# A change to a kernel

A Trainium2 kernel in Tile for eight cores. Each change is traced through the code before it is run; then its result is given, and at the end why.

## The inputs

From the reference program:

~~~python
D_MODEL = 1024
BATCH = 1
SEQ = 1024
DEPTH = 1
N_META = 16
CONF_DIM = D_MODEL
CONF_KERNEL = 31
SSM_EXPAND = 2
D_INNER = SSM_EXPAND * D_MODEL
SSM_HEADDIM = 64
SSM_HEADS = D_INNER // SSM_HEADDIM
SSM_GROUPS = 4
HEADS_PER_GROUP = SSM_HEADS // SSM_GROUPS
D_STATE = 128
SSM_CONV = 7
CHUNK = 128
META_PAD = CHUNK - N_META
XBC_DIM = D_INNER + 2 * SSM_GROUPS * D_STATE
D_FF = -(-8 * D_MODEL // (3 * 256)) * 256
IN_SPLITS = (CONF_DIM, CONF_DIM, D_INNER, D_INNER, SSM_GROUPS * D_STATE, SSM_GROUPS * D_STATE,
             SSM_HEADS, SSM_HEADS, D_MODEL, D_MODEL)
IN_DIM = sum(IN_SPLITS)
EPS = 1e-6
kernel_name = "gated_conformer_bissd_hybrid_block"
_first_inputs = setup_float32
_narrow_inputs = setup_float32
~~~

The reference program's inputs, by name, type and shape, before any split over the cores:

~~~text
x: bfloat16 [1, 1024, 1024]
meta_tokens: bfloat16 [16, 1024]
norm_mix: bfloat16 [1, 1024]
w_in: bfloat16 [1, 1024, 9280]
conv_dw_w: bfloat16 [1, 31, 1024]
conv_dw_b: bfloat16 [1, 1024]
conv_ln_g: bfloat16 [1, 1024]
conv_ln_b: bfloat16 [1, 1024]
conv_out_w: bfloat16 [1, 1024, 1024]
ssm_conv_w: bfloat16 [1, 7, 3072]
ssm_conv_b: bfloat16 [1, 3072]
dt_bias_f: bfloat16 [1, 32]
dt_bias_b: bfloat16 [1, 32]
a_log_f: bfloat16 [1, 32]
a_log_b: bfloat16 [1, 32]
ssm_d: bfloat16 [1, 32]
ssm_norm_w: bfloat16 [1, 2048]
ssm_out_w: bfloat16 [1, 2048, 1024]
w_o: bfloat16 [1, 1024, 1024]
norm_ffn: bfloat16 [1, 1024]
w_gate: bfloat16 [1, 1024, 2816]
w_up: bfloat16 [1, 1024, 2816]
w_down: bfloat16 [1, 2816, 1024]
norm_final: bfloat16 [1024]
~~~

## The kernel

This version passes the check below. Lines that stand in the diff are not repeated here, as marked.

~~~python
import numpy as np
import ml_dtypes
from concourse import mybir
import concourse.bass as bass
from concourse.kernels.custom_comms import mesh
AF = mybir.ActivationFunctionType
OP = mybir.AluOpType
BF = mybir.dt.bfloat16
F32 = mybir.dt.float32
ALL = ("core_a", "core_b", "hbm")
G8 = [list(range(8))]
T = 1040
NEG = -1.0e30
def input_shard_spec():
    return {
        "conv_dw_w": (None, None, ALL),
        "conv_dw_b": (None, ALL),
        "dt_bias_f": (None, ALL),
        "dt_bias_b": (None, ALL),
# ... lines 20 to 25 stand in the diff
    q = np.arange(128)[None, :]
    tri = np.concatenate([(p <= q), (p >= q), (p > q), (p < q), np.ones((128, 128)), (p == q)], axis=1).astype(np.float32)
    ident = (p == q).astype(np.float32)
    maskf = np.where(p <= q, 0.0, NEG)
    maskb = np.where(p >= q, 0.0, NEG)
    r = np.arange(128)
    onesA = np.zeros((128, 4, 128), np.float32)
    for i in range(4):
        onesA[32 * i + 12:32 * i + 24, i, :] = 1.0
    blk = np.zeros((128, 4), np.float32)
    blk[r, r // 32] = 1.0
    ind = np.zeros((128, 4), np.float32)
    ind[r, r % 4] = 1.0
    bfc = np.concatenate([ident, maskf, maskb, np.ones((128, 128)), onesA.reshape(128, 512), blk, ind], axis=1)
    return tri, bfc.astype(ml_dtypes.bfloat16)
def kernel(tc, ins, outs):
    nc = tc.nc
    V, S, P, PE = nc.vector, nc.scalar, nc.gpsimd, nc.tensor
    tri_np, bfc_np = _consts()
    tri_d = nc.inline_tensor(tri_np, name="c_tri")
    bfc_d = nc.inline_tensor(bfc_np, name="c_bf")
    pid = nc.sync.partition_id()
    grp = pid // 2
    from contextlib import ExitStack
    with ExitStack() as es:
# ... lines 51 to 113 stand in the diff
        ones = bfc[:, 384:512]
        onesA = bfc[:, 512:1024].rearrange("p (i l) -> p i l", i=4)
# ... lines 116 to 260 stand in the diff
        a4 = adt.rearrange("p c (d h) -> p c d h", d=2)
        mm(cview[:, :, 0], tri[:, 0:128], a4[:, :, 0], True, True)
        mm(cview[:, :, 1], tri[:, 128:256], a4[:, :, 1], True, True)
# ... lines 264 to 280 stand in the diff
                sv = src[:, 0:8, :].rearrange("p c (d h) -> p c d h", d=2)
                V.tensor_copy(o, sv)
                if i < 2:
                    V.tensor_tensor(sv, sv, o, OP.subtract)
        split(VL, 0, Q2[:])
        split(VR, 12, cumv)
        tl, tr = ps(BF), ps(BF)
        for j in range(4):
            PE.transpose(tl[:, j * 128:(j + 1) * 128], VL[:, 2 * j:2 * j + 2].rearrange("p c d r -> p (c d r)"), ident)
            PE.transpose(tr[:, j * 128:(j + 1) * 128], VR[:, 2 * j:2 * j + 2].rearrange("p c d r -> p (c d r)"), ident)
        for j in range(4):
            V.tensor_tensor(L4[:, j], tl[:, j * 128:(j + 1) * 128].unsqueeze(1).to_broadcast([128, 4, 128]),
# ... lines 293 to 333 stand in the diff
            return Pst[:, c + 1, 256:512]
        def rec(E, src, c, d0):
            tmp_ = rtmp[d0]
            E.tensor_tensor(tmp_[:].rearrange("p (h q) -> p h q", h=4), src.rearrange("p (h q) -> p h q", h=4),
                            dec[:, c, 4 * d0:4 * d0 + 4].unsqueeze(2).to_broadcast([128, 4, 64]), OP.mult)
            o = Pst[:, c, 256 * d0:256 * d0 + 256]
            E.tensor_tensor(o, tmp_[:], o, OP.add)
        for c in range(7):
            rec(V, SF(c), c, 0)
# ... lines 343 to 348 stand in the diff
            g = ps()
            mm(g[:, 0:128], cv[:, 2, j0:j0 + 128], cv[:, 3, j0:j0 + 128], True, True)
            gs_ = gsm[c % 2]
            S.activation(gs_[:], g[:, 0:128], AF.Copy)
            j = c // 2
            for d0, e_, msk, cc in [(0, ef, maskf, cf), (1, eb, maskb, cb)]:
                i = (c % 2) * 2 + d0
                b = ps()
                R_ = R4[:, j].rearrange("p h l -> p (h l)")
                mm(b[:], ident, msk.unsqueeze(1).to_broadcast([128, 4, 128]), True, False)
                mm(b[:], L4[:, j, i], R_, False, True)
                S.activation(e_[:], b[:].rearrange("p (h l) -> p h l", h=4), AF.Exp)
                if d0 == 1 and c == 7:
                    continue
                b = ps()
                mm(b[:], onesA[:, i], R_, True, True)
                S.activation(cc[:], b[:].rearrange("p (h l) -> p h l", h=4), AF.Exp)
                V.tensor_tensor(cc[:], cc[:], cv[:, 3, j0:j0 + 128].unsqueeze(1).to_broadcast([128, 4, 128]), OP.mult)
            V.tensor_tensor(m_[:], ef[:], eb[:], OP.add)
            V.tensor_tensor(m2[:], m_[:], gs_[:].unsqueeze(1).to_broadcast([128, 4, 128]), OP.mult)
            if c % 4 == 0:
                ypb = [ps(), ps()]
            for pr in range(2):
                for step in range(3):
                    for hh in range(2):
                        h = 2 * pr + hh
                        o = ypb[pr][64 * hh:64 * hh + 64, (c % 4) * 128:(c % 4) * 128 + 128]
                        last = 2 if c < 7 else 1
                        if step == 0:
                            mm(o, xbt[:, c, 64 * h:64 * h + 64], m2[:, h], True, False)
                        elif step == 1:
                            mm(o, SF(c)[:, 64 * h:64 * h + 64], cf[:, h], False, last == 1)
                        elif c < 7:
# ... lines 382 to 433 stand in the diff
                dd = 4 * hf + dt4
# ... lines 435 to 461 stand in the diff
                dd = 4 * hf + dt4
                for k in range(16):
# ... lines 464 to 491 stand in the diff
            bg, bu = ps(), ps()
            for k in range(8):
# ... lines 494 to 505 stand in the diff
            for hf in range(2):
                mm(dn[hf][:], h1T[:, k], wd[:, k, 512 * hf:512 * hf + 512], k == 0, k == 21)
        for hf in range(2):
            V.tensor_tensor(h3[:, 512 * hf:512 * hf + 512], dn[hf][:], h2[:, 512 * hf:512 * hf + 512], OP.add)
# ... lines 510 to 518 stand in the diff
~~~

## The check

Each version is built for the chip and then run in the instruction-level simulator with its race detector on. The run must end, and the outputs must be finite and agree with the reference within bounds. A version can fail by a data race, a semaphore race, a deadlock, NaN or inf, wrong values, a read of memory that it has not written, or a refusal by the build. The simulator fills memory that was never written with NaN and refuses most reads of bytes that still belong to an earlier tile. Tile gives a tile its slot at its first write; tiles of one tag take their slots in the order in which the code first writes them, while other ready work may be reordered; a deadlock over slots is found when the kernel is built.

## Change 1, to the kernel above

~~~diff
--- before.py
+++ after.py
@@ -20,6 +20,7 @@
         "a_log_f": (None, ALL),
         "a_log_b": (None, ALL),
         "ssm_d": (None, ALL),
+        "ssm_norm_w": (None, ALL),
     }
 def _consts():
     p = np.arange(128)[:, None]
@@ -51,63 +52,79 @@
         W = es.enter_context(tc.sbuf_pool(name="W", bufs=1))
         X = es.enter_context(tc.sbuf_pool(name="X", bufs=1))
         PS = es.enter_context(tc.psum_pool(name="PS", bufs=8))
-        top = [0]
-        def A(name, shape, dt=BF, at=None):
-            n = int(np.prod(shape[1:])) * mybir.dt.size(dt)
-            n = (n + 63) // 64 * 64
-            if at is None:
-                at = top[0]
-                top[0] += n
-            return X.tile(list(shape), dt, name=name, tag=name, offset=at)
+        class Reg:
+            def __init__(self, pool, start, end):
+                self.pool, self.p, self.end, self.start = pool, start, end, start
+            def __call__(self, name, shape, dt=BF):
+                n = int(np.prod(shape[1:])) * mybir.dt.size(dt)
+                n = (n + 31) // 32 * 32
+                at = self.p
+                self.p += n
+                assert self.p <= self.end, (name, self.p, self.end)
+                return self.pool.tile(list(shape), dt, name=name, tag=name, offset=at)
         def ps(dt=F32):
             return PS.tile([128, 512 if dt == F32 else 1024], dt, name="b", tag="b")
         def mm(out, lhsT, rhs, start, stop):
             return PE.matmul(out, lhsT, rhs, start=start, stop=stop)
         wcs = W.tile([128, 24, 1024], BF, name="wcs", tag="wcs", offset=0)
-        wo = W.tile([128, 8, 1024], BF, name="wo", tag="wo", offset=49152)
-        hnT = A("hnT", [128, 8, T])
-        wA = A("wA", [128, 8, 1288])
-        dgs = A("dgs", [128, 28, 128])
-        th = A("th", [128, 1024])
-        assert top[0] >= 45056
-        xt0 = top[0]
-        top[0] += 6144
-        junk = A("junk", [128, 1024])
-        dg0 = top[0]
-        dgc = A("dgc", [128, 31, 128])
-        raw = A("raw", [128, 4, T + 6])
-        apad = A("apad", [128, T + 16])
-        cv = A("cv", [128, 4, T])
-        sz = A("sz", [128, 2, 1024])
-        xbt = A("xbt", [128, 9, 384])
-        assert top[0] >= 90112, top[0]
-        xt = [A(f"xt{i}", [128, 1024], at=dg0 + 7936 + 2048 * i) for i in range(9)]
-        bfc = A("bfc", [128, 1032])
-        vrow = A("vrow", [128, 128])
-        vec = A("vec", [128, 128], F32)
-        st = A("st", [128, 32], F32)
-        smalls = A("smalls", [128, 64], F32)
-        vT = A("vT", [128, 8, 2, 128])
-        aR = A("aR", [128, 8, 128])
-        gR = A("gR", [128, 8, 2, 128])
-        vR = A("vR", [128, 8, 2, 128])
-        lns = A("lns", [128, 6, 128], F32)
-        half = A("half", [128, 128], F32)
-        ov0 = top[0]
-        gT = A("gT", [128, 8, 2, 128])
-        aC = A("aC", [128, 1024])
-        tri = A("tri", [128, 768], F32)
-        VL = A("VL", [128, 8, 2, 32])
-        VR = A("VR", [128, 8, 2, 32])
-        L4 = A("L4", [128, 4, 4, 128])
-        R4 = A("R4", [128, 4, 4, 128])
-        Pst = A("Pst", [128, 9, 512])
-        rtmp = [A(f"rtmp{i}", [128, 256]) for i in range(2)]
-        xw = [A(f"xw{i}", [128, 2, 4, 64], at=dg0 + 12288 + 1024 * i) for i in range(2)]
-        gsm = [A(f"gsm{i}", [128, 128], at=dg0 + 15360 + 256 * i) for i in range(2)]
-        vtmp = A("vtmp", [128, 512], at=dg0 + 14336)
-        print("SBUF X bytes", top[0], ov0)
-        sm = [[A(f"sm{i}_{k}", [128, 4, 128], at=dg0 + 1024 * (6 * i + k)) for k in range(6)] for i in range(2)]
+        RW_ = Reg(W, 49152, 65536)
+        sm = [[RW_(f"sm{i}_{k}", [128, 4, 128]) for k in range(6)] for i in range(2)]
+        xw = [RW_(f"xw{i}", [128, 2, 4, 64]) for i in range(2)]
+        R0 = Reg(X, 0, 45056)
+        hn = R0("hn", [128, 8, 8, 128])
+        hm = R0("hm", [128, 8, 16])
+        wt = {}
+        for key, w in [("dt", 8), ("gg", 128), ("gv", 128), ("xs", 256), ("B", 128), ("C", 128), ("z", 256), ("gc", 128), ("gs", 128)]:
+            wt[key] = R0("w_" + key, [128, 8, w])
+        mine = R0("mine", [128, 8, 128])
+        xm = R0("xm", [128, 1024])
+        xsc = R0("xsc", [128, 1024])
+        R1 = Reg(X, 45056, 90112)
+        dgc = R1("dgc", [128, 31, 128])
+        dgs = R1("dgs", [128, 28, 128])
+        raw0 = R1.p
+        raw = R1("raw", [128, 4, T + 6])
+        raw1 = R1.p
+        apad = R1("apad", [128, T + 16])
+        cv = R1("cv", [128, 4, T])
+        sz = R1("sz", [128, 2, 1024])
+        xbt = R1("xbt", [128, 9, 384])
+        R2 = Reg(X, 90112, 147200)
+        bfc = R2("bfc", [128, 1032])
+        vrow0 = R2("vrow0", [128, 128])
+        vrow = R2("vrow", [128, 128])
+        vec0 = R2("vec0", [128, 8], F32)
+        vec = R2("vec", [128, 128], F32)
+        st = R2("st", [128, 16], F32)
+        smalls = R2("smalls", [128, 64], F32)
+        half = R2("half", [128, 8], F32)
+        dcol_bf = R2("dcol", [128, 2])
+        dtb_bf = R2("dtb", [128, 16])
+        D = [R2(f"D{i}", [128, 9, 8], F32) for i in range(8)]
+        dec = R2("dec", [128, 9, 8], F32)
+        wst = R2("wst", [128, 9, 8], F32)
+        Q2 = R2("Q2", [128, 9, 8], F32)
+        tri = R2("tri", [128, 768], F32)
+        xown = R2("xown", [128, 1024])
+        th0 = R2.p
+        th = R2("th", [128, 1024])
+        vt0 = R2.p
+        vT = R2("vT", [128, 8, 264])
+        vt1 = R2.p
+        vR = R2("vR", [128, 8, 264])
+        aR = R2("aR", [128, 8, 128])
+        gR = R2("gR", [128, 8, 2, 128])
+        mc = R2("mc", [128, 8, 128])
+        lns = R2("lns", [128, 4, 128], F32)
+        gt0 = R2.p
+        VL = R2("VL", [128, 8, 2, 32])
+        VR = R2("VR", [128, 8, 2, 32])
+        R2.p = gt0 + 4096
+        ssd0 = R2.p
+        L4 = R2("L4", [128, 4, 4, 128])
+        R4 = R2("R4", [128, 4, 4, 128])
+        Pst = R2("Pst", [128, 9, 512])
+        ssd1 = R2.p
         ident = bfc[:, 0:128]
         maskf = bfc[:, 128:256]
         maskb = bfc[:, 256:384]
@@ -116,145 +133,136 @@
         blk = bfc[:, 1024:1028]
         ind = bfc[:, 1028:1032]
         x = ins["x"][0]
-        nc.sync.dma_start(out=bfc[:], in_=bfc_d[:, :])
         win = ins["w_in"][0].rearrange("(k p) n -> p k n", p=128)
-        NT = 9
-        xtiles = {}
-        def load_x(c):
-            t = xt[c]
-            if c == 8:
-                nc.sync.dma_start(out=t[0:16], in_=ins["meta_tokens"][:, :])
-            else:
-                nc.sync.dma_start(out=t[:], in_=x[c * 128:(c + 1) * 128, :])
-            return t
-        V.memset(smalls[:, 0:1], -0.5)
-        order = [8, 0, 1, 2, 3, 4, 5, 6, 7]
-        xts = [load_x(c) for c in order]
+        nc.sync.dma_start(out=xown[:], in_=x[bass.ds(pid * 128, 128), :])
+        nc.scalar.dma_start(out=vrow0[0:8, :], in_=ins["norm_mix"][0].rearrange("(r c) -> r c", c=128))
+        nc.scalar.dma_start(out=bfc[:], in_=bfc_d[:, :])
+        nc.sync.dma_start(out=xm[0:16], in_=ins["meta_tokens"][:, :])
+        def wl(key, o, w, off):
+            nc.sync.dma_start(out=wt[key][:, :, o:o + w], in_=win[:, :, bass.ds(off, w)])
+        wl("gg", 0, 128, pid * 128 + 1024)
+        wl("gv", 0, 128, pid * 128)
+        wl("dt", 0, 4, pid * 4 + 7168)
+        wl("dt", 4, 4, pid * 4 + 7200)
+        wl("xs", 0, 256, pid * 256 + 4096)
+        wl("B", 0, 128, grp * 128 + 6144)
+        wl("C", 0, 128, grp * 128 + 6656)
+        wl("z", 0, 256, pid * 256 + 2048)
+        wl("gc", 0, 128, pid * 128 + 7232)
+        wl("gs", 0, 128, pid * 128 + 8256)
+        nc.sync.dma_start(out=wcs[:, 0:8], in_=ins["conv_out_w"][0].rearrange("(k p) n -> p k n", p=128))
+        nc.sync.dma_start(out=wcs[:, 8:24], in_=ins["ssm_out_w"][0].rearrange("(k p) n -> p k n", p=128))
+        V.memset(half[:], -0.5)
         V.memset(vrow[:], 0.0)
-        V.memset(smalls[:, 0:1], -0.5)
+        def norm_t(t, n, dst, i):
+            ss, rr, r2 = st[:, i:i + 1], st[:, 2 + i:3 + i], st[:, 4 + i:5 + i]
+            S.activation(th[:n], t[:n], AF.Square, accum_out=ss[:n])
+            V.tensor_scalar(rr[:n], ss[:n], 1.0 / 1024, 1e-6, OP.mult, OP.add)
+            P.tensor_tensor(r2[:n], rr[:n], half[:n, 0:1], OP.pow)
+            V.tensor_scalar(xsc[:n], t[:n], r2[:n], None, OP.mult)
+            pp = ps(BF)
+            for k in range(8):
+                PE.transpose(pp[:, k * 128:k * 128 + n], xsc[:n, k * 128:(k + 1) * 128], ident[:n, :n])
+            V.tensor_tensor(dst, pp[:].rearrange("p (k t) -> p k t", k=8)[:, :, :n],
+                            vec0[:].unsqueeze(2).to_broadcast([128, 8, n]), OP.mult)
+        pt = ps(BF)
+        PE.transpose(pt[:, 0:8], vrow0[0:8, :], ident[0:8, 0:8])
+        V.tensor_copy(vec0[:], pt[:, 0:8])
+        norm_t(xown, 128, mine[:], 0)
+        mesh.tile_mesh_allgather_device(tc, hn[:].rearrange("p r k t -> p r (k t)"), mine[:].rearrange("p k t -> p (k t)"),
+                                        "R p f -> S p R f", replica_groups=G8)
+        norm_t(xm, 16, hm[:], 1)
         rows = 0
         RW = {}
-        def vload(eng, keys, src, n, view=None):
+        def vload(keys, src, n):
             nonlocal rows
-            dst = vrow[rows:rows + n, :]
-            eng.dma_start(out=dst, in_=src)
+            nc.scalar.dma_start(out=vrow[rows:rows + n, :], in_=src)
             for k_, r_ in keys:
                 RW[k_] = rows + r_
             rows += n
         sreg = nc.scalar.partition_id()
         sg2 = sreg // 2
-        Q = nc.scalar
         sw = ins["ssm_conv_w"][0]
         sbias = ins["ssm_conv_b"][0:1, :]
-        vload(Q, [("nm", 0)], ins["norm_mix"][0].rearrange("(r c) -> r c", c=128), 8)
-        vload(Q, [("dww", 0)], ins["conv_dw_w"][0], 31)
-        vload(Q, [("sw0", 0)], sw[:, bass.ds(sreg * 256, 128)], 7)
-        vload(Q, [("sw1", 0)], sw[:, bass.ds(sreg * 256 + 128, 128)], 7)
-        vload(Q, [("sw2", 0)], sw[:, bass.ds(sg2 * 128 + 2048, 128)], 7)
-        vload(Q, [("sw3", 0)], sw[:, bass.ds(sg2 * 128 + 2560, 128)], 7)
-        vload(Q, [("sb0", 0), ("sb1", 1)], sbias[0, bass.ds(sreg * 256, 256)].rearrange("(r c) -> r c", c=128), 2)
-        vload(Q, [("sb2", 0)], sbias[:, bass.ds(sg2 * 128 + 2048, 128)], 1)
-        vload(Q, [("sb3", 0)], sbias[:, bass.ds(sg2 * 128 + 2560, 128)], 1)
-        vload(Q, [("dwb", 0)], ins["conv_dw_b"][:, :], 1)
-        vload(Q, [("nf", 0)], ins["norm_ffn"][0].rearrange("(r c) -> r c", c=128), 8)
-        vload(Q, [("lg", 0)], ins["conv_ln_g"][0].rearrange("(r c) -> r c", c=128), 8)
-        vload(Q, [("lb", 0)], ins["conv_ln_b"][0].rearrange("(r c) -> r c", c=128), 8)
-        vload(Q, [("nw", 0)], ins["ssm_norm_w"][0].rearrange("(r c) -> r c", c=128), 16)
+        vload([("dww", 0)], ins["conv_dw_w"][0], 31)
+        vload([("sw0", 0)], sw[:, bass.ds(sreg * 256, 128)], 7)
+        vload([("sw1", 0)], sw[:, bass.ds(sreg * 256 + 128, 128)], 7)
+        vload([("sw2", 0)], sw[:, bass.ds(sg2 * 128 + 2048, 128)], 7)
+        vload([("sw3", 0)], sw[:, bass.ds(sg2 * 128 + 2560, 128)], 7)
+        vload([("sb0", 0), ("sb1", 1)], sbias[0, bass.ds(sreg * 256, 256)].rearrange("(r c) -> r c", c=128), 2)
+        vload([("sb2", 0)], sbias[:, bass.ds(sg2 * 128 + 2048, 128)], 1)
+        vload([("sb3", 0)], sbias[:, bass.ds(sg2 * 128 + 2560, 128)], 1)
+        vload([("dwb", 0)], ins["conv_dw_b"][:, :], 1)
+        vload([("nf", 0)], ins["norm_ffn"][0].rearrange("(r c) -> r c", c=128), 8)
+        vload([("lg", 0)], ins["conv_ln_g"][0].rearrange("(r c) -> r c", c=128), 8)
+        vload([("lb", 0)], ins["conv_ln_b"][0].rearrange("(r c) -> r c", c=128), 8)
+        vload([("nw", 0)], ins["ssm_norm_w"][0].rearrange("(r c) -> r c", c=128), 2)
         assert rows <= 128
-        pg = nc.gpsimd.partition_id()
-        dcol_bf = A("dcol", [128, 2])
-        dtb_bf = A("dtb", [128, 16])
         for i, k in enumerate(["dt_bias_f", "dt_bias_b", "a_log_f", "a_log_b"]):
-            nc.gpsimd.dma_start(out=dtb_bf[:, 4 * i:4 * i + 4], in_=ins[k][0:1, :].to_broadcast([128, 4]))
-        nc.gpsimd.dma_start(out=tri[:], in_=tri_d[:, :])
+            nc.scalar.dma_start(out=dtb_bf[:, 4 * i:4 * i + 4], in_=ins[k][0:1, :].to_broadcast([128, 4]))
+        nc.scalar.dma_start(out=tri[:], in_=tri_d[:, :])
         sd = ins["ssm_d"][:, :]
         for h in range(4):
-            nc.gpsimd.dma_start(out=dcol_bf[64 * (h % 2):64 * (h % 2) + 64, h // 2:h // 2 + 1],
+            nc.scalar.dma_start(out=dcol_bf[64 * (h % 2):64 * (h % 2) + 64, h // 2:h // 2 + 1],
                                 in_=sd[0:1, h:h + 1].to_broadcast([64, 1]))
-        OFF = dict(gv=0, gg=128, xs=256, B=512, C=640, z=768, gc=1024, gs=1152, dt=1280)
-        def wl(o, w, off):
-            nc.sync.dma_start(out=wA[:, :, o:o + w], in_=win[:, :, bass.ds(off, w)])
-        wl(OFF["gg"], 128, pid * 128 + 1024)
-        wl(OFF["gv"], 128, pid * 128)
-        wl(OFF["xs"], 256, pid * 256 + 4096)
-        wl(OFF["B"], 128, grp * 128 + 6144)
-        wl(OFF["C"], 128, grp * 128 + 6656)
-        wl(OFF["dt"], 4, pid * 4 + 7168)
-        wl(OFF["dt"] + 4, 4, pid * 4 + 7200)
-        wl(OFF["z"], 256, pid * 256 + 2048)
-        wl(OFF["gc"], 128, pid * 128 + 7232)
-        wl(OFF["gs"], 128, pid * 128 + 8256)
-        nc.sync.dma_start(out=wcs[:, 0:8], in_=ins["conv_out_w"][0].rearrange("(k p) n -> p k n", p=128))
-        nc.sync.dma_start(out=wcs[:, 8:24], in_=ins["ssm_out_w"][0].rearrange("(k p) n -> p k n", p=128))
-        nc.sync.dma_start(out=wo[:], in_=ins["w_o"][0].rearrange("(k p) n -> p k n", p=128))
         pt = ps(BF)
         PE.transpose(pt[:, 0:128], vrow[:], ident)
         V.tensor_copy(vec[:], pt[:, 0:128])
         def vc(key, j=0):
             return vec[:, RW[key] + j:RW[key] + j + 1]
-        for i, c in enumerate(order):
-            t = xts[i]
-            n = 16 if c == 8 else 128
-            ss, rr, r2 = st[:, i:i + 1], st[:, 9 + i:10 + i], st[:, 18 + i:19 + i]
-            S.activation(junk[:n], t[:n], AF.Square, accum_out=ss[:n])
-            V.tensor_scalar(rr[:n], ss[:n], 1.0 / 1024, 1e-6, OP.mult, OP.add)
-            P.tensor_tensor(r2[:n], rr[:n], smalls[:n, 0:1], OP.pow)
-            V.tensor_scalar(t[:n], t[:n], r2[:n], None, OP.mult)
-            pp = ps(BF)
-            for k in range(8):
-                PE.transpose(pp[:, k * 128:k * 128 + n], t[:n, k * 128:(k + 1) * 128], ident[:n, :n])
-            j0 = 0 if c == 8 else 16 + c * 128
-            V.tensor_tensor(hnT[:, :, j0:j0 + n], pp[:].rearrange("p (k t) -> p k t", k=8)[:, :, :n],
-                            vec[:, RW["nm"]:RW["nm"] + 8].unsqueeze(2).to_broadcast([128, 8, n]), OP.mult)
-        SEG = [(16, 512), (528, 512)]
-        def proj(o, meta):
-            outp = []
-            segs = SEG + ([(0, 16)] if meta else [])
-            for (s, n) in segs:
-                b = ps()
-                for k in range(8):
-                    mm(b[:, :n], wA[:, k, o:o + 128], hnT[:, k, s:s + n], k == 0, k == 7)
-                outp.append((b, s, n))
-            return outp
         for k in range(31):
-            e = V if k % 2 else P
-            e.tensor_scalar(dgc[:, k], ident, vc("dww", k), 0.5, OP.mult, OP.mult)
+            V.tensor_scalar(dgc[:, k], ident, vc("dww", k), 0.5, OP.mult, OP.mult)
         for i in range(4):
             for k in range(7):
-                e = V if k % 2 else P
-                e.tensor_scalar(dgs[:, i * 7 + k], ident, vc(f"sw{i}", k), None, OP.mult)
+                V.tensor_scalar(dgs[:, i * 7 + k], ident, vc(f"sw{i}", k), None, OP.mult)
         P.memset(apad[:, T:T + 16], 0.0)
         P.memset(raw[:, :, 0:3], 0.0)
         P.memset(raw[:, :, T + 3:T + 6], 0.0)
-        for (bg, s, n), (bv, _, _) in zip(proj(OFF["gg"], True), proj(OFF["gv"], True)):
+        dr, ab, dtt, lnd, adt, cumv, sufv, tmp = [z_[:] for z_ in D]
+        P.memset(dr, -60.0)
+        P.memset(VL[:], 0.0)
+        P.memset(VR[:], 0.0)
+        P.memset(VL[:, :, :, 12:24], 1.0)
+        P.memset(VR[:, :, :, 0:12], 1.0)
+        nega = smalls[:, 32:40]
+        S.activation(nega, dtb_bf[:, 8:16], AF.Exp)
+        V.tensor_scalar(nega, nega, -1.0, None, OP.mult)
+        SEG = [(16, 512), (528, 512)]
+        def proj(w, meta):
+            outp = []
+            for (s, n) in SEG + ([(0, 16)] if meta else []):
+                b = ps()
+                for k in range(8):
+                    r_ = hn[:, (s - 16) // 128:(s - 16) // 128 + 4, k, :] if n == 512 else hm[:, k, :]
+                    o_ = b[:].rearrange("p (r t) -> p r t", r=4) if n == 512 else b[:, :16]
+                    mm(o_, w[:, k, :], r_, k == 0, k == 7)
+                outp.append((b, s, n))
+            return outp
+        dps = ps()
+        for c in range(9):
+            n = 128 if c < 8 else 16
+            for k in range(8):
+                mm(dps[:n, c * 8:c * 8 + 8], hn[:, c, k, :] if c < 8 else hm[:, k, :], wt["dt"][:, k, :], k == 0, k == 7)
+        V.tensor_tensor(D[0][:, 0:8, :], dps[:, 0:64].rearrange("p (c e) -> p c e", c=8),
+                        dtb_bf[:, 0:8].unsqueeze(1).to_broadcast([128, 8, 8]), OP.add)
+        V.tensor_tensor(D[0][:16, 8, :], dps[:16, 64:72], dtb_bf[:16, 0:8], OP.add)
+        V.scalar_tensor_tensor(ab, dr, -1.0, dr, OP.mult, OP.min)
+        for (bg, s, n), (bv, _, _) in zip(proj(wt["gg"], True), proj(wt["gv"], True)):
             tt = th[:, (s - 16) % 1024:(s - 16) % 1024 + n] if n == 512 else smalls[:, 16:32]
             S.activation(tt, bg[:, :n], AF.Tanh, scale=0.5)
             V.scalar_tensor_tensor(apad[:, s:s + n], tt, 1.0, bv[:, :n], OP.add, OP.mult)
-        for i, o in enumerate([OFF["xs"], OFF["xs"] + 128, OFF["B"], OFF["C"]]):
-            for (b, s, n) in proj(o, True):
-                S.activation(raw[:, i, 3 + s:3 + s + n], b[:, :n], AF.Copy)
-        dps = ps()
-        for c in range(9):
-            n = 128 if c < 8 else 16
-            j0 = 16 + c * 128 if c < 8 else 0
-            for k in range(8):
-                mm(dps[:n, c * 8:c * 8 + 8], hnT[:, k, j0:j0 + n], wA[:, k, 1280:1288], k == 0, k == 7)
-        D = [A(f"D{i}", [128, 9, 8], F32) for i in range(8)]
-        dr, ab, dtt, lnd, adt, cumv, sufv, tmp = [z_[:] for z_ in D]
-        P.memset(dr, -60.0)
-        V.tensor_tensor(D[0][:, 0:8, :], dps[:, 0:64].rearrange("p (c e) -> p c e", c=8),
-                        dtb_bf[:, 0:8].unsqueeze(1).to_broadcast([128, 8, 8]), OP.add)
-        V.tensor_tensor(D[0][:16, 8, :], dps[:16, 64:72], dtb_bf[:16, 0:8], OP.add)
-        nega = smalls[:, 32:40]
-        S.activation(nega, dtb_bf[:, 8:16], AF.Exp)
-        V.tensor_scalar(nega, nega, -1.0, None, OP.mult)
-        V.scalar_tensor_tensor(ab, dr, -1.0, dr, OP.mult, OP.min)
         S.activation(ab, ab, AF.Exp)
         S.activation(ab, ab, AF.Ln, bias=1.0)
         V.scalar_tensor_tensor(dtt, dr, 0.0, ab, OP.max, OP.add)
         V.tensor_scalar(tmp, dtt, 1e-18, None, OP.max)
         S.activation(lnd, tmp, AF.Ln)
         V.tensor_tensor(adt, dtt, nega.unsqueeze(1).to_broadcast([128, 9, 8]), OP.mult)
+        for i, w in enumerate([wt["xs"][:, :, 0:128], wt["xs"][:, :, 128:256], wt["B"], wt["C"]]):
+            for q, (b, s, n) in enumerate(proj(w, True)):
+                if q == 0:
+                    S.activation(raw[:, i, 3 + s:3 + s + n], b[:, :n], AF.Copy)
+                else:
+                    V.tensor_copy(raw[:, i, 3 + s:3 + s + n], b[:, :n])
         cps = ps()
         cview = cps[:, 0:72].rearrange("p (c d h) -> p c d h", c=9, d=2)
         sview = cps[:, 72:144].rearrange("p (c d h) -> p c d h", c=9, d=2)
@@ -264,17 +272,19 @@
         mm(sview[:, :, 0], tri[:, 256:384], a4[:, :, 0], True, True)
         mm(sview[:, :, 1], tri[:, 384:512], a4[:, :, 1], True, True)
         mm(cps[:, 144:216], tri[:, 512:640], adt.rearrange("p c e -> p (c e)"), True, True)
-        dec = A("dec", [128, 9, 8], F32)
-        wst = A("wst", [128, 9, 8], F32)
         V.tensor_copy(cumv, cps[:, 0:72].rearrange("p (c e) -> p c e", c=9))
         V.tensor_tensor(sufv, cps[:, 72:144].rearrange("p (c e) -> p c e", c=9), lnd, OP.add)
-        Qv = lnd
-        P.memset(VL[:], 0.0)
-        P.memset(VR[:], 0.0)
-        P.memset(VL[:, :, :, 12:24], 1.0)
-        P.memset(VR[:, :, :, 0:12], 1.0)
-        Q2 = A("Q2", [128, 9, 8], F32)
         V.tensor_tensor(Q2[:], lnd, cumv, OP.subtract)
+        S.activation(dec[:], cps[:, 144:216].rearrange("p (c e) -> p c e", c=9), AF.Exp)
+        S.activation(wst[:], sufv, AF.Exp)
+        aC = X.tile([128, 1024], BF, name="aC", tag="aC", offset=th0)
+        for hf in range(2):
+            b = ps()
+            for k in range(31):
+                o = 512 * hf + 1 + k
+                mm(b[:], dgc[:, k], apad[:, o:o + 512], k == 0, k == 30)
+            S.activation(aC[:, 512 * hf:512 * hf + 512], b[:], AF.Identity, bias=vc("dwb"))
+        mesh.tile_mesh_alltoall_device(tc, aR[:], aC[:].rearrange("p (s t) -> p s t", s=8), replica_groups=G8)
         def split(dst, off, src):
             for i in range(3):
                 o = dst[:, :, :, off + 4 * i:off + 4 * i + 4]
@@ -293,41 +303,79 @@
                             blk.unsqueeze(2).to_broadcast([128, 4, 128]), OP.mult)
             V.tensor_tensor(R4[:, j], tr[:, j * 128:(j + 1) * 128].unsqueeze(1).to_broadcast([128, 4, 128]),
                             ind.unsqueeze(2).to_broadcast([128, 4, 128]), OP.mult)
-        for hf in range(2):
-            b = ps()
-            for k in range(31):
-                o = 512 * hf + 1 + k
-                mm(b[:], dgc[:, k], apad[:, o:o + 512], k == 0, k == 30)
-            S.activation(aC[:, 512 * hf:512 * hf + 512], b[:], AF.Identity, bias=vc("dwb"))
-        mesh.tile_mesh_alltoall_device(tc, aR[:], aC[:].rearrange("p (s t) -> p s t", s=8), replica_groups=G8)
-        for j in range(2):
-            for (b, s, n) in proj(OFF["z"] + 128 * j, False):
-                S.activation(sz[:, j, s - 16:s - 16 + n], b[:, :n], AF.Silu)
         for i in range(4):
             for (s, n) in SEG + ([(0, 16)] if i < 3 else []):
                 b = ps()
                 for k in range(7):
                     mm(b[:, :n], dgs[:, i * 7 + k], raw[:, i, s + k:s + k + n], k == 0, k == 6)
                 S.activation(cv[:, i, s:s + n], b[:, :n], AF.Silu, bias=vc(f"sb{i}"))
-        for gi, o in enumerate([OFF["gc"], OFF["gs"]]):
-            for hf, (b, s, n) in enumerate(proj(o, False)):
-                S.activation(gT[:, 4 * hf:4 * hf + 4, gi, :], b[:].rearrange("p (a b) -> p a b", a=4), AF.Tanh, scale=0.5)
-        mesh.tile_mesh_alltoall_device(tc, gR[:].rearrange("p s g t -> p s (g t)"), gT[:].rearrange("p s g t -> p s (g t)"), replica_groups=G8)
-        S.activation(dec[:], cps[:, 144:216].rearrange("p (c e) -> p c e", c=9), AF.Exp)
-        S.activation(wst[:], sufv, AF.Exp)
-        for c in [8, 0, 1, 2, 3, 4, 5, 6, 7]:
+        chunks = [8, 0, 1, 2, 3, 4, 5, 6, 7]
+        def state1(c):
             n = 128 if c < 8 else 16
             j0 = 16 + c * 128 if c < 8 else 0
             b = ps(BF)
             for i in range(3):
                 PE.transpose(b[:n, i * 128:(i + 1) * 128], cv[:, i, j0:j0 + n], ident)
-            S.activation(xbt[:n, c, :], b[:n, 0:384], AF.Copy)
+            V.tensor_copy(xbt[:n, c, :], b[:n, 0:384])
             w_ = xw[c % 2]
             P.tensor_tensor(w_[:n], xbt[:n, c, 0:256].rearrange("p (h q) -> p h q", h=4).unsqueeze(1).to_broadcast([n, 2, 4, 64]),
                             wst[:n, c, :].rearrange("p (d h) -> p d h", d=2).unsqueeze(3).to_broadcast([n, 2, 4, 64]), OP.mult)
+        def state2(c):
+            n = 128 if c < 8 else 16
             b2 = ps()
-            mm(b2[:], xbt[:n, c, 256:384], w_[:n].rearrange("p d h q -> p (d h q)"), True, True)
+            mm(b2[:], xbt[:n, c, 256:384], xw[c % 2][:n].rearrange("p d h q -> p (d h q)"), True, True)
             S.activation(Pst[:, c, :], b2[:], AF.Copy)
+        gT = X.tile([128, 8, 2, 128], BF, name="gT", tag="gT", offset=gt0)
+        def z_unit(j, q):
+            s = SEG[q][0]
+            b = ps()
+            for k in range(8):
+                mm(b[:].rearrange("p (r t) -> p r t", r=4), wt["z"][:, k, 128 * j:128 * j + 128], hn[:, 4 * q:4 * q + 4, k, :], k == 0, k == 7)
+            S.activation(sz[:, j, s - 16:s - 16 + 512], b[:], AF.Silu)
+        def g_unit(gi, q):
+            b = ps()
+            for k in range(8):
+                mm(b[:].rearrange("p (r t) -> p r t", r=4), wt[["gc", "gs"][gi]][:, k, :], hn[:, 4 * q:4 * q + 4, k, :], k == 0, k == 7)
+            S.activation(gT[:, 4 * q:4 * q + 4, gi, :], b[:].rearrange("p (a b) -> p a b", a=4), AF.Tanh, scale=0.5)
+        units = [lambda: g_unit(0, 0), lambda: g_unit(0, 1), lambda: g_unit(1, 0), lambda: g_unit(1, 1),
+                 lambda: z_unit(0, 0), lambda: z_unit(0, 1), lambda: z_unit(1, 0), lambda: z_unit(1, 1), lambda: None]
+        for i, c in enumerate(chunks):
+            state1(c)
+            units[i]()
+            state2(c)
+            if i == 3:
+                mesh.tile_mesh_alltoall_device(tc, gR[:].rearrange("p s g t -> p s (g t)"), gT[:].rearrange("p s g t -> p s (g t)"), replica_groups=G8)
+        wg = X.tile([128, 8, 2816], BF, name="wg", tag="wg", offset=0)
+        nc.sync.dma_start(out=wg[:], in_=ins["w_gate"][0].rearrange("(k p) n -> p k n", p=128))
+        RR = Reg(X, raw0, raw1)
+        ln = RR("ln", [128, 8, 128])
+        sq = RR("sq", [128, 8, 128])
+        aN = RR("aN", [128, 8, 128])
+        RD = Reg(X, 45056, 45056 + 7936)
+        gsm = [RD(f"gsm{i}", [128, 128]) for i in range(2)]
+        vtmp = [RD(f"vtmp{i}", [128, 512]) for i in range(2)]
+        vsq = RD("vsq", [128, 2, 512])
+        rtmp = [RD(f"rtmp{i}", [128, 256]) for i in range(2)]
+        V.tensor_tensor(sq[:], aR[:], aR[:], OP.mult)
+        b = ps()
+        for k in range(8):
+            mm(b[:, 0:1], aR[:, k], ones[:, 0:1], k == 0, k == 7)
+        for k in range(8):
+            mm(b[:, 1:2], sq[:, k], ones[:, 0:1], k == 0, k == 7)
+        sc = lns[:, 0, 0:16]
+        V.tensor_scalar(sc[:, 0:2], b[:, 0:2], 1.0 / 1024, None, OP.mult)
+        V.tensor_tensor(sc[:, 2:3], sc[:, 0:1], sc[:, 0:1], OP.mult)
+        V.scalar_tensor_tensor(sc[:, 3:4], sc[:, 1:2], 1e-6, sc[:, 2:3], OP.add, OP.subtract)
+        P.tensor_tensor(sc[:, 4:5], sc[:, 3:4], half[:, 0:1], OP.pow)
+        identf = tri[:, 640:768]
+        V.tensor_scalar(lns[:, 1], identf, sc[:, 0:1], None, OP.mult)
+        V.tensor_scalar(lns[:, 2], identf, sc[:, 4:5], None, OP.mult)
+        b = ps()
+        mm(b[:, 0:256], tri[:, 512:640], lns[:, 1:3].rearrange("p a t -> p (a t)"), True, True)
+        V.tensor_tensor(ln[:], aR[:], b[:, 0:128].unsqueeze(1).to_broadcast([128, 8, 128]), OP.subtract)
+        V.tensor_tensor(ln[:], ln[:], b[:, 128:256].unsqueeze(1).to_broadcast([128, 8, 128]), OP.mult)
+        for k in range(8):
+            S.activation(aN[:, k], ln[:, k], AF.Silu, scale=vc("lg", k), bias=vc("lb", k))
         def SF(c):
             return Pst[:, 8 if c == 0 else c - 1, 0:256]
         def SB_(c):
@@ -343,6 +391,7 @@
         for c in range(6, 0, -1):
             rec(P, SB_(c), c, 1)
         ypb = None
+        ssb = ps()
         for c in range(8):
             j0 = 16 + c * 128
             ef, eb, m_, m2, cf, cb = sm[c % 2]
@@ -382,52 +431,18 @@
                             mm(o, SB_(c)[:, 64 * h:64 * h + 64], cb[:, h], False, True)
             if c % 4 == 3:
                 q0 = (c // 4) * 512
+                s0 = 4 * (c // 4)
                 for pr in range(2):
-                    V.scalar_tensor_tensor(vtmp[:], cv[:, pr, 16 + q0:16 + q0 + 512], dcol_bf[:, pr:pr + 1], ypb[pr][:], OP.mult, OP.add)
-                    V.tensor_tensor(vT[:, 4 * (c // 4):4 * (c // 4) + 4, pr, :], vtmp[:].rearrange("p (s t) -> p s t", s=4),
-                                    sz[:, pr, q0:q0 + 512].rearrange("p (s t) -> p s t", s=4), OP.mult)
-        mesh.tile_mesh_alltoall_device(tc, vR[:].rearrange("p s g t -> p s (g t)"), vT[:].rearrange("p s g t -> p s (g t)"), replica_groups=G8)
-        wg = A("wg", [128, 8, 2816], at=0)
-        wd = W.tile([128, 22, 1024], BF, name="wd", tag="wd", offset=0)
-        nc.sync.dma_start(out=wg[:], in_=ins["w_gate"][0].rearrange("(k p) n -> p k n", p=128))
-        BASE = [ov0]
-        def B(name, shape, dt=BF):
-            n = int(np.prod(shape[1:])) * mybir.dt.size(dt)
-            n = (n + 63) // 64 * 64
-            at = BASE[0]
-            BASE[0] += n
-            assert at + n <= 146000, (name, at, n)
-            return X.tile(list(shape), dt, name=name, tag=name, offset=at)
-        xo = B("xo", [128, 1024])
-        nfb = B("nfb", [128, 1024])
-        h2 = B("h2", [128, 1024], F32)
-        nc.gpsimd.dma_start(out=xo[:], in_=x[bass.ds(pg * 128, 128), :])
-        nc.gpsimd.dma_start(out=nfb[:], in_=ins["norm_final"][:].unsqueeze(0).to_broadcast([128, 1024]))
-        ln = A("ln", [128, 8, 128], at=xt0)
-        sq = A("sq", [128, 8, 128], at=xt0 + 2048)
-        V.memset(half[:], -0.5)
-        aN = A("aN", [128, 8, 128], at=xt0 + 4096)
-        V.tensor_tensor(sq[:], aR[:], aR[:], OP.mult)
-        b = ps()
-        for k in range(8):
-            mm(b[:, 0:1], aR[:, k], ones[:, 0:1], k == 0, k == 7)
-        for k in range(8):
-            mm(b[:, 1:2], sq[:, k], ones[:, 0:1], k == 0, k == 7)
-        sc = lns[:, 0, 0:16]
-        V.tensor_scalar(sc[:, 0:2], b[:, 0:2], 1.0 / 1024, None, OP.mult)
-        V.tensor_tensor(sc[:, 2:3], sc[:, 0:1], sc[:, 0:1], OP.mult)
-        V.scalar_tensor_tensor(sc[:, 3:4], sc[:, 1:2], 1e-6, sc[:, 2:3], OP.add, OP.subtract)
-        P.tensor_tensor(sc[:, 4:5], sc[:, 3:4], half[:, 0:1], OP.pow)
-        identf = tri[:, 640:768]
-        V.tensor_scalar(lns[:, 1], identf, sc[:, 0:1], None, OP.mult)
-        V.tensor_scalar(lns[:, 2], identf, sc[:, 4:5], None, OP.mult)
-        b = ps()
-        mm(b[:, 0:256], tri[:, 512:640], lns[:, 1:3].rearrange("p a t -> p (a t)"), True, True)
-        V.tensor_tensor(ln[:], aR[:], b[:, 0:128].unsqueeze(1).to_broadcast([128, 8, 128]), OP.subtract)
-        V.tensor_tensor(ln[:], ln[:], b[:, 128:256].unsqueeze(1).to_broadcast([128, 8, 128]), OP.mult)
-        for k in range(8):
-            S.activation(aN[:, k], ln[:, k], AF.Silu, scale=vc("lg", k), bias=vc("lb", k))
-        mc = A("mc", [128, 8, 128], at=xt0 + 6144)
+                    V.scalar_tensor_tensor(vtmp[pr][:], cv[:, pr, 16 + q0:16 + q0 + 512], dcol_bf[:, pr:pr + 1], ypb[pr][:], OP.mult, OP.add)
+                    V.tensor_tensor(vtmp[pr][:], vtmp[pr][:], sz[:, pr, q0:q0 + 512], OP.mult)
+                    S.activation(vsq[:, pr], vtmp[pr][:], AF.Square)
+                    V.tensor_scalar(vT[:, s0:s0 + 4, 128 * pr:128 * pr + 128], vtmp[pr][:].rearrange("p (s t) -> p s t", s=4), vc("nw", pr), None, OP.mult)
+                for s in range(4):
+                    for pr in range(2):
+                        mm(ssb[:, s0 + s:s0 + s + 1], vsq[:, pr, 128 * s:128 * s + 128], ones[:, 0:1], pr == 0, pr == 1)
+                V.tensor_copy(vT[:, s0:s0 + 4, 256], ssb[:, s0:s0 + 4])
+                V.tensor_tensor(vT[:, s0:s0 + 4, 257], ssb[:, s0:s0 + 4], vT[:, s0:s0 + 4, 256], OP.subtract)
+        mesh.tile_mesh_alltoall_device(tc, vR[:], vT[:], replica_groups=G8)
         for hf in range(2):
             b = ps()
             for dt4 in range(4):
@@ -435,27 +450,37 @@
                 for k in range(8):
                     mm(b[:, dt4 * 128:dt4 * 128 + 128], wcs[:, k, dd * 128:dd * 128 + 128], aN[:, k], k == 0, k == 7)
             V.scalar_tensor_tensor(mc[:, 4 * hf:4 * hf + 4], gR[:, 4 * hf:4 * hf + 4, 0, :], 1.0, b[:].rearrange("p (s t) -> p s t", s=4), OP.add, OP.mult)
-        wu = A("wu", [128, 8, 2816], at=45056)
+        wo = W.tile([128, 8, 1024], BF, name="wo", tag="wo", offset=49152)
+        wu = X.tile([128, 8, 2816], BF, name="wu", tag="wu", offset=45056)
+        nc.sync.dma_start(out=wo[:], in_=ins["w_o"][0].rearrange("(k p) n -> p k n", p=128))
         nc.sync.dma_start(out=wu[:], in_=ins["w_up"][0].rearrange("(k p) n -> p k n", p=128))
-        sv = B("sv", [128, 8, 2, 128])
-        vN = B("vN", [128, 8, 2, 128])
-        V.tensor_tensor(sv[:], vR[:], vR[:], OP.mult)
-        b = ps()
-        for g in range(4):
-            for q in range(4):
-                mm(b[:, g:g + 1], sv[:, 2 * g + q // 2, q % 2], ones[:, 0:1], q == 0, q == 3)
-        sg4 = B("sg4", [128, 8], F32)
-        V.tensor_scalar(sg4[:, 0:4], b[:, 0:4], 1.0 / 512, 1e-6, OP.mult, OP.add)
-        P.tensor_tensor(sg4[:, 4:8], sg4[:, 0:4], half[:, 0:4], OP.pow)
-        rsd = B("rsd", [128, 4, 128])
-        for g in range(4):
-            V.tensor_scalar(rsd[:, g], ident, sg4[:, 4 + g:5 + g], None, OP.mult)
+        RB = Reg(X, ssd0, ssd1)
+        RV = Reg(X, vt0, vt1)
+        RG = Reg(X, gt0, gt0 + 4096)
+        nfb = RB("nfb", [128, 1024])
+        h2 = RB("h2", [128, 1024], F32)
+        vN = RB("vN", [128, 8, 2, 128])
+        mT = RB("mT", [128, 8, 128])
+        hb = RB("hb", [128, 1024])
+        hT = RB("hT", [128, 8, 128])
+        hj = X.tile([128, 1024], BF, name="hj", tag="hj", offset=th0)
+        sg = [RG(f"sg{i}", [128, 512]) for i in range(2)]
+        fin = RG("fin", [128, 1024])
+        rsd = RV("rsd", [128, 4, 128])
+        rsb = RV("rsb", [128, 4, 128])
+        sg4 = RV("sg4", [128, 16], F32)
+        s2 = RV("s2", [128, 8], F32)
+        nc.sync.dma_start(out=nfb[:], in_=ins["norm_final"][:].unsqueeze(0).to_broadcast([128, 1024]))
+        V.tensor_reduce(sg4[:, 0:4], vR[:, :, 256:258].rearrange("p (g r) e -> p g r e", g=4), mybir.AxisListType.XY, OP.add)
+        V.tensor_scalar(sg4[:, 4:8], sg4[:, 0:4], 1.0 / 512, 1e-6, OP.mult, OP.add)
+        P.tensor_tensor(sg4[:, 8:12], sg4[:, 4:8], half[:, 0:4], OP.pow)
+        V.tensor_tensor(rsd[:], ident.unsqueeze(1).to_broadcast([128, 4, 128]), sg4[:, 8:12].unsqueeze(2).to_broadcast([128, 4, 128]), OP.mult)
         rb = ps()
         mm(rb[:], ones, rsd[:].rearrange("p g t -> p (g t)"), True, True)
-        rsg = rb[:].rearrange("p (g t) -> p g t", g=4)
-        for k in range(16):
-            V.scalar_tensor_tensor(vN[:, k // 2, k % 2], vR[:, k // 2, k % 2], vc("nw", k), rsg[:, k // 4], OP.mult, OP.mult)
-        mT = B("mT", [128, 8, 128])
+        S.activation(rsb[:], rb[:].rearrange("p (g t) -> p g t", g=4), AF.Copy)
+        for g in range(4):
+            V.tensor_tensor(vN[:, 2 * g:2 * g + 2], vR[:, 2 * g:2 * g + 2, 0:256].rearrange("p r (a t) -> p r a t", a=2),
+                            rsb[:, g].unsqueeze(1).unsqueeze(1).to_broadcast([128, 2, 2, 128]), OP.mult)
         for hf in range(2):
             b = ps()
             for dt4 in range(4):
@@ -464,28 +489,31 @@
                     mm(b[:, dt4 * 128:dt4 * 128 + 128], wcs[:, 8 + k, dd * 128:dd * 128 + 128], vN[:, k // 2, k % 2], k == 0, k == 15)
             V.scalar_tensor_tensor(mT[:, 4 * hf:4 * hf + 4], gR[:, 4 * hf:4 * hf + 4, 1, :], 1.0, b[:].rearrange("p (s t) -> p s t", s=4), OP.add, OP.mult)
             V.tensor_tensor(mT[:, 4 * hf:4 * hf + 4], mT[:, 4 * hf:4 * hf + 4], mc[:, 4 * hf:4 * hf + 4], OP.add)
+        wd = W.tile([128, 22, 1024], BF, name="wd", tag="wd", offset=0)
         nc.sync.dma_start(out=wd[:], in_=ins["w_down"][0].rearrange("(k p) n -> p k n", p=128))
         for hf in range(2):
             b = ps()
             for k in range(8):
                 mm(b[:], mT[:, k], wo[:, k, 512 * hf:512 * hf + 512], k == 0, k == 7)
-            V.scalar_tensor_tensor(h2[:, 512 * hf:512 * hf + 512], b[:], 0.5, xo[:, 512 * hf:512 * hf + 512], OP.mult, OP.add)
-        s2 = B("s2", [128, 8], F32)
-        hj = B("hj", [128, 1024])
-        hb = B("hb", [128, 1024])
-        hT = B("hT", [128, 8, 128])
+            V.scalar_tensor_tensor(h2[:, 512 * hf:512 * hf + 512], b[:], 0.5, xown[:, 512 * hf:512 * hf + 512], OP.mult, OP.add)
+            S.activation(hb[:, 512 * hf:512 * hf + 512], h2[:, 512 * hf:512 * hf + 512], AF.Copy)
+            pp = ps(BF)
+            for k in range(4):
+                PE.transpose(pp[:, k * 128:(k + 1) * 128], hb[:, 512 * hf + k * 128:512 * hf + (k + 1) * 128], ident)
+            V.tensor_tensor(hT[:, 4 * hf:4 * hf + 4], pp[:, 0:512].rearrange("p (k t) -> p k t", k=4),
+                            vec[:, RW["nf"] + 4 * hf:RW["nf"] + 4 * hf + 4].unsqueeze(2).to_broadcast([128, 4, 128]), OP.mult)
         S.activation(hj[:], h2[:], AF.Square, accum_out=s2[:, 0:1])
         V.tensor_scalar(s2[:, 1:2], s2[:, 0:1], 1.0 / 1024, 1e-6, OP.mult, OP.add)
         P.tensor_tensor(s2[:, 2:3], s2[:, 1:2], half[:, 0:1], OP.pow)
-        V.tensor_scalar(hb[:], h2[:], s2[:, 2:3], None, OP.mult)
-        pp = ps(BF)
-        for k in range(8):
-            PE.transpose(pp[:, k * 128:(k + 1) * 128], hb[:, k * 128:(k + 1) * 128], ident)
-        V.tensor_tensor(hT[:], pp[:].rearrange("p (k t) -> p k t", k=8),
-                        vec[:, RW["nf"]:RW["nf"] + 8].unsqueeze(2).to_broadcast([128, 8, 128]), OP.mult)
         h1 = W.tile([128, 2816], BF, name="h1", tag="h1", offset=49152)
-        sg = [B(f"sg{i}", [128, 512]) for i in range(2)]
         h1T = W.tile([128, 22, 128], BF, name="h1T", tag="h1T", offset=49152 + 5632)
+        def ffn_t(nb):
+            o = nb * 512
+            n = 512 if nb < 5 else 256
+            pp = ps(BF)
+            for q in range(n // 128):
+                PE.transpose(pp[:, q * 128:(q + 1) * 128], h1[:, o + q * 128:o + (q + 1) * 128], ident)
+            S.activation(h1T[:, 4 * nb:4 * nb + n // 128], pp[:, :n].rearrange("p (a t) -> p a t", t=128), AF.Copy)
         for nb in range(6):
             o = nb * 512
             n = 512 if nb < 5 else 256
@@ -494,12 +522,11 @@
                 mm(bg[:, :n], hT[:, k], wg[:, k, o:o + n], k == 0, k == 7)
             for k in range(8):
                 mm(bu[:, :n], hT[:, k], wu[:, k, o:o + n], k == 0, k == 7)
-            S.activation(sg[nb % 2][:, :n], bg[:, :n], AF.Silu)
-            V.tensor_tensor(h1[:, o:o + n], bu[:, :n], sg[nb % 2][:, :n], OP.mult)
-            pp = ps(BF)
-            for q in range(n // 128):
-                PE.transpose(pp[:, q * 128:(q + 1) * 128], h1[:, o + q * 128:o + (q + 1) * 128], ident)
-            S.activation(h1T[:, 4 * nb:4 * nb + n // 128], pp[:, :n].rearrange("p (a t) -> p a t", t=128), AF.Copy)
+            S.activation(sg[nb % 2][:, :n], bg[:, :n], AF.Silu, scale=s2[:, 2:3])
+            V.scalar_tensor_tensor(h1[:, o:o + n], bu[:, :n], s2[:, 2:3], sg[nb % 2][:, :n], OP.mult, OP.mult)
+            if nb:
+                ffn_t(nb - 1)
+        ffn_t(5)
         h3 = W.tile([128, 1024], F32, name="h3", tag="h3", offset=49152 + 11264)
         dn = [ps(), ps()]
         for k in range(22):
@@ -510,9 +537,7 @@
         S.activation(hj[:], h3[:], AF.Square, accum_out=s2[:, 3:4])
         V.tensor_scalar(s2[:, 4:5], s2[:, 3:4], 1.0 / 1024, 1e-6, OP.mult, OP.add)
         P.tensor_tensor(s2[:, 5:6], s2[:, 4:5], half[:, 0:1], OP.pow)
-        fin = B("fin", [128, 1024])
         V.scalar_tensor_tensor(fin[:], h3[:], s2[:, 5:6], nfb[:], OP.mult, OP.mult)
-        allo = A("allo", [128, 8, 1024], at=0)
+        allo = X.tile([128, 8, 1024], BF, name="allo", tag="allo", offset=0)
         mesh.tile_mesh_allgather_device(tc, allo[:], fin[:], "R p f -> S p R f", replica_groups=G8)
         nc.sync.dma_start(out=outs[0][0].rearrange("(r p) f -> p r f", p=128), in_=allo[:])
-        print("SBUF X bytes total", top[0], BASE[0])
~~~

### Trace

1. The diff in order.
   - Spec: `ssm_norm_w` is sharded eight ways.
   - Allocation: `A` becomes `Reg` regions. `vT` and `vR` become [128, 8, 264].
   - Front: each core normalises one 128-token slab, and an allgather fills `hn`. Meta tokens go to `hm`, and `nw` takes 2 rows.
   - Diagonals move to the vector engine. The dt, conv, gate and z work is reordered, and `gT` is placed over `VL`/`VR`.
   - State work splits into `state1`, a unit and `state2`. `wg` loads earlier, and LayerNorm moves before the scan.
   - SSD loop: a new PSUM tile `ssb`, `vsq`, and columns 256 and 257 of `vT`. The last alltoall takes `vR[:], vT[:]`.
   - Tail: `sg4` from the received sums, `rsb`, unnormalised `hT`, FFN scaled by `s2[:, 2:3]`, transposes delayed by one block, new placements.

2. Do the regions fit?
   - R0: 16384 + 256 + 20608 (weights) + 3 × 2048 = 43392, under 45056.
   - R1: 7936 + 7168 + 8384 + 2112 + 8320 + 4096 + 6912 = 44928, under 45056 by 128.
   - R2: 9792 bytes through `tri`, 13888 through `th`, 22336 through `vR`, 32576 through `lns`, 36672 at `ssd0`, 54080 at `ssd1`; the limit is 57088.
   - W ends at 65536 and X at 90112 + 54080 = 144192, together 209728. The Trainium skill's SBUF page gives about 208 KiB usable, 212992. The sums hold.

3. Does any overlay come before the last use of what it covers?
   - `aC` at `th0` is first written after the tanh into `th`. `hj` follows the alltoall of `aC`.
   - `gT` (4096) follows the `VL`/`VR` transposes. `sg` and `fin` (2048 + 2048) follow the `gT` exchange.
   - `wg` follows `z_unit(1, 1)`, the last reader of R0.
   - `ln`, `sq`, `aN` (6144 of 8384) follow the last `raw` matmul. The RD tiles (5632 of 7936) follow the last `dgc` matmul.
   - `wu` follows the `aN` matmuls. `wo` follows the last `sm`/`xw` read, `wd` the last `wcs` read, `h1` the last `wo` read.
   - RB takes 16384 of 17408 after the scan. RV takes 2144 of 4224 after the exchange of `vT`.
   No new tile waits on a read that the code places after it.

4. Is the gathered layout read consistently? `hn` is [p, rank, k, t]. For s = 16, `(s - 16) // 128` is 0 and ranks 0 to 3 are read; for s = 528 it is 4 and ranks 4 to 7 are read. The output `b` is viewed as [128, 4, 128], the same 512 columns. The meta case reads `hm[:, k, :]` into 16 columns. For dt, c = 0, 4, 7 read `hn[:, c, k, :]` and c = 8 reads `hm` into 16 partitions; `D[0]` was set to -60 before. Shapes agree.

5. Are the small tables written before they are read? `vrow` is cleared, and its rows sum to 31 + 28 + 2 + 1 + 1 + 1 + 8 + 8 + 8 + 2 = 90. `vec0` comes from eight DMA rows through a transpose. `half` is set before the first `pow`. `raw` has borders 0:3 and 1043:1046 cleared and its body filled over 1040 tokens. `apad` is read up to 512 + 1 + 30 + 512 = 1055 of 1056. The sharded `nw` gives 256 values, two rows, matching channels 128·pr + p of the core. All are covered.

6. Can `ssb` exhaust the eight banks or lose a sum? It is first written at c = 3 and read at c = 3 and c = 7. With two `ypb` tiles held as well, five banks remain. For each column, pr = 0 starts and pr = 1 stops before the next column starts. The PSUM page of the Trainium skill says a start clears bits over the bank, not data, so columns 0 to 3 keep their values while 4 to 7 are made. No group is left open. The suspicion closes.

7. Are the new operands legal? `V.tensor_tensor(vT[:, s0:s0 + 4, 257], ssb..., vT[..., 256], OP.subtract)` has one PSUM input. The pow on `P` uses SBUF only. `rsb` is copied from PSUM by the scalar engine. `sg4[:, 0:4]` is fp32, from four groups of two sources by two columns. Nothing here breaks an engine's memory rule.

8. Is the normalisation still right? `vsq` is squared before `nw` is applied; `ssb` has tokens on partitions; column 256 holds the rounded sum and 257 its remainder. A receiver adds both over sources 2g and 2g + 1, which is 512 channels, and divides by 512. In the FFN, `s2[:, 2:3]` scales both the Silu input and the up product, equal to scaling the token's column of `hT`. Delayed transposes write `h1T` blocks 0 to 4 inside the loop, and `ffn_t(5)` writes 20 and 21. The arithmetic closes.

9. Who writes every byte of `vT`, width 264, before `mesh.tile_mesh_alltoall_device(tc, vR[:], vT[:], ...)`? At c = 3, s0 = 0: pr = 0 writes columns 0:128 of slabs 0 to 3, pr = 1 writes 128:256, then columns 256 and 257 are written. At c = 7, s0 = 4: the same columns for slabs 4 to 7. Columns 258 to 263, twelve bytes in each of eight slabs on all partitions, appear in no write. The memsets touch `half`, `vrow`, `apad`, `raw`, `dr`, `VL` and `VR` only. The region of `vT` is shared by no earlier tile, so nothing else left values there.

10. Does the exchange read those columns? Source and destination are the full tiles, so each slab of 264 elements is moved. The other exchanged buffers differ: `mine`, `aC`, `gT` and `fin` are filled completely. On the receiving side, `vN` reads 0:256 and `sg4` reads 256:258, so the pad does no harm to the values. The send itself still reads SBUF bytes that this version never wrote, holding the simulator's NaN fill.

11. Weighing. Space, overlays, PSUM groups and values close. The open place is the full-width read of `vT`, certain on every schedule. The check lists a read of unwritten memory as a failure; whether a copy of unused padding trips it is the uncertainty, and if it does not, the outputs should agree. The forecast is a refusal at that exchange as an uninitialised read.

Verdict before the run: it reads memory that it has not written, or goes out of bounds (chance of passing: 36 in 100).

### Result

The version read memory that it had not written, or went out of bounds.

~~~text
concourse.bass_interp.WorkerFailure: Worker process crashed during simulation: 3 (exit code 1), 5 (exit code 1)
Worker 3 raised RuntimeError: Attempt to read data for sbuf tensor vT_165 (id: 66) accessed memory that's partially uninitialized
(The other workers' errors are in this exception's `raised`, and on stderr.)
~~~

## Trying a fix

Step 9 of the trace already finds this fault, and step 10 names the reader: columns 258 to 263 of `vT`, which no line writes, go out with `mesh.tile_mesh_alltoall_device(tc, vR[:], vT[:], replica_groups=G8)`. The message's "sbuf tensor vT_165" is that tile, and "partially uninitialized" fits six unwritten columns of 264 per slab.

~~~diff
--- before.py
+++ after.py
@@ -221,4 +221,5 @@
         dr, ab, dtt, lnd, adt, cumv, sufv, tmp = [z_[:] for z_ in D]
         P.memset(dr, -60.0)
+        P.memset(vT[:, :, 256:264], 0.0)
         P.memset(VL[:], 0.0)
         P.memset(VR[:], 0.0)
~~~

The memset covers columns 256 to 263 of all eight slabs, and the loop later rewrites 256 and 257, so with the loop's writes every byte sent is defined. `vT` is first written earlier, but its bytes belong to no earlier tile, and `rsd` and its neighbours still wait for the exchange. No space is added. The risk left is a fault behind this one, in the exchange's 528-byte rows or in the tail, which the run stopped before reaching. Chance of passing: 80 in 100.

The patched version passed the check.

The run confirms that a writer for columns 256 to 263 is enough in simulation, and that no fault stood behind the first. The patched version was not run on a chip. It removes the uninitialised read that the check reports; no result used those bytes, so by the code the outputs do not depend on the added memset, and what it changes is only that the check is satisfied. It gives up no part of the change and costs one more Pool instruction. Declaring `vT` and `vR` with 258 columns is another place to mend, not run.

## Why change 1 failed

The deciding rule is in the check: a send of a whole tile like this one fails if it reads memory that was never written, even if no result uses it. The kernel before the change had `vT` as [128, 8, 2, 128], filled completely, so its exchange was safe.

On a chip the old bytes would be copied into `vR` columns 258 to 263, and the code reads only `0:256` and `256:258` there, so only the checker objects (not run).

The trace in hindsight. The forecast was right. Step 9 decided it, and step 10 tied it to the full-width send; both hold. The recounts hold: 44928 bytes in R1, 54080 in R2, 209728 together, 90 rows in `vrow`, 12 bytes of padding per slab. The result settles the doubt in step 11: a copy of unused padding does trip the check. The patched version passed, which supports the closings on space, overlays, PSUM groups and values in simulation.

To carry over. When a change widens an exchanged tile for alignment or extra columns, list the writers of every column up to the full width and compare them with what the exchange reads, since a whole-tile send reads the padding too.
